# A change to a kernel

A Trainium2 kernel in raw Bass. Each change is traced through the code before it is run; then its result is given, and at the end why.

## The inputs

From the reference program:

~~~python
D_MODEL = 1024
BATCH = 1
SEQ = 256
DEPTH = 2
GRID_W = 64
CTX_LEN = 256
N_HEADS = 8
N_KV_HEADS = 2
HEAD_DIM = 128
Q_PER_KV = N_HEADS // N_KV_HEADS
ROPE_THETA = 10000.0
Q_BLOCK = 128
GLA_HEADS = 4
GLA_DK = D_MODEL // 2 // GLA_HEADS
GLA_DV = D_MODEL // GLA_HEADS
GLA_RANK = 16
GLA_TAU = 16.0
GLA_CHUNK = 64
CONV_CH = D_MODEL
CONV_WIDTH = 31
D_FF = -(-8 * D_MODEL // (3 * 256)) * 256
ALPHA = (2.0 * DEPTH) ** 0.25
BETA = (8.0 * DEPTH) ** -0.25
NORM_EPS = 1e-6
ATT_Q = N_HEADS * HEAD_DIM
ATT_KV = N_KV_HEADS * HEAD_DIM
GLA_K = GLA_HEADS * GLA_DK
GLA_V = GLA_HEADS * GLA_DV
N_BRANCH = 3
MEM_SPLITS = (ATT_KV, ATT_KV, GLA_K, GLA_V, 2 * GLA_RANK)
REST_SPLITS = (ATT_Q, GLA_K, GLA_V, 2 * CONV_CH, N_BRANCH * D_MODEL)
MEM_COLS = sum(MEM_SPLITS)
IN_COLS = MEM_COLS + sum(REST_SPLITS)
D_MIX = D_MODEL
N_MIXERS = 4
D_GROUP = D_MIX // N_MIXERS
MLA_HEADS = 4
MLA_Q_RANK = D_MODEL // 4
MLA_KV_RANK = D_MODEL // 8
MLA_NOPE = 64
MLA_ROPE = 32
CONV_WIDTH_2 = 3
def setup_inputs(seed=0):
    out = dict(first_inputs(seed))
    for name, value in second_inputs(seed + 1).items():
        if name != "x":
            out[name + "_2"] = value
    return out
def setup_inputs(seed=0):
    import zlib
    import numpy as np
    out = dict(_drawn_inputs(seed))
    spreads = {}
    factors = {'ctx': 4.276,
     'c_ctx': 3.286,
     'b_ada': 3.908,
     'q_norm': 38.585,
     'k_norm': 40.969,
     'gla_w_a2': 8.0,
     'gla_b_a': 5.518,
     'gla_norm': 58.639,
     'conv_b_dw': 8.0,
     'conv_ln_g': 35.425,
     'conv_ln_b': 30.262,
     'mla_q_norm_2': 3.652}
    for name, (base, spread) in spreads.items():
        noise = np.random.default_rng([zlib.crc32(name.encode()), seed]).standard_normal(out[name].shape)
        drawn = base * np.exp(spread * noise) if base else spread * noise
        out[name] = jnp.asarray(drawn.astype(out[name].dtype))
    for name, factor in factors.items():
        out[name] = (out[name] * factor).astype(out[name].dtype)
    return out
~~~

## The kernel

This version passes the check below. Parts that the changes do not touch are left out, as marked.

~~~python
import concourse.bass as bass
import numpy as np
from concourse import mybir
from concourse.alu_op_type import AluOpType as ALU
from contextlib import ExitStack
P = 128
D = 1024
KC = D // P
S = 256
QT = S // P
CTX, LAT = 0, 1
DEPTH = 2
EPS = 1e-6
ALPHA = (2.0 * DEPTH) ** 0.25
HEADS, KVH, DH = 8, 2, 128
GH, GDK, GDV, RANK, TAU = 4, 128, 256, 16, 16.0
# ... lines 17 to 63 left out
    def up(self, name, k=1):
        self.of[name] = self.of.get(name, 0) + k
        return self.of[name]
# ... lines 67 to 78 left out
    at = ADA_FIRST if s == CTX else l * sum(ADA_COUNTS[0, LAT])
# ... lines 80 to 101 left out
IDLE = 10
# ... lines 103 to 116 left out
def program(nc, stream, first_in, ada_in, xt_in, cvec_in, vec1_in, vec2_in, glr_in, a2_in, const1_in, const2_in, small2_in, mask_in, out):
# ... lines 118 to 122 left out
    with ExitStack() as ctx:
# ... lines 124 to 138 left out
        M = sb("M", [P, KC, S])
# ... lines 140 to 147 left out
        std = sb("std", [P, 2, S])
        rstd = sb("rstd", [P, S])
        tmp = sb("tmp", [P, S])
# ... lines 151 to 155 left out
        mod = sb("mod", [P, DEPTH, 48, 2])
# ... lines 157 to 172 left out
        K = view(arena, 0, KVH, 2 * S)
# ... lines 174 to 178 left out
        Z = view(arena, 32 * S, 2 * GH, S)
        DL = view(arena, 32 * S, 2, GH, S)
        B = view(arena, 40 * S, 2 * GH, S)
        A = view(arena, 48 * S, GH, QT, S)
        rbuf = s_f32[:, 0:KC, :]
        O = s_f32[:, HALF:HALF + KC, :]
        HAT = O.rearrange("p (h d) t -> p h d t", d=2)
        KT = [s_f32[:, at:at + 2, :].rearrange("p a (b k) -> p (a b) k", k=P) for at in (KC, HALF + KC)]
        Q = view(arena, 16 * S, HEADS, S)
# ... lines 188 to 197 left out
        W = view(arena, 40 * S, KC, S)
# ... lines 199 to 227 left out
        def c1(name):
            at, n = CONST1[name]
            return const1[:, at:at + n]
# ... lines 231 to 233 left out
        def v1(l, name, c=0):
            at = VEC1[name][0] + c
            return vec1[:, l, at:at + 1]
# ... lines 237 to 240 left out
        aux = [ctx.enter_context(nc.psum_tensor(f"aux{i}", [P, 512], F32)) for i in range(4)]
        landed = [sem(f"landed{i}") for i in range(RAW)]
        group_landed = [[sem(f"group_landed{g}_{i}") for i in range(2)] for g in range(len(FIRST_GROUPS))]
        NAMES = ("hi_ready",
# ... lines 245 to 248 left out
                 "params", "vec_landed", "c_landed", "ada_landed", "glu_ready", "x_landed", "b2_landed", "stored",
                 "c_ready",
                 "glr_split",
# ... lines 252 to 258 stand in the diff
                 "row_ready", "spread_done", "qk_normed", "rot_done", "qk_ready",
                 "s_done", "nb_ready", "p_ready", "pn_ready", "pt_done", "pt_ready", "o_done", "o_hi", "o_ready",
                 "ln_ready", "diff_ready", "lev_exp", "lev_ready", "gram_done", "a_copied", "hat_diff", "hat_exp", "hat_ready",
                 "og_ready", "dve_step", "act_step", "pooled_ready", "yb_ready", "fin_ready")
        sems = {name: sem(name) for name in NAMES}
        block = ctx.enter_context(nc.Block())
        class Place:
# ... lines 266 to 271 left out
            def up(self, name, k=1):
                return self.n.up(name, k)
            def now(self, name):
                return self.n.at(name)
# ... lines 276 to 281 left out
        def _(sp):
# ... lines 283 to 304 left out
            sp.dma_start(out, W[:, :, :]).then_inc(sems["stored"], 16)
# ... lines 306 to 308 left out
        def _(pe):
# ... lines 310 to 435 left out
            def mean_chunk(x, k):
                mm = pe.matmul(aux[0][:, 0:S], c1("mean1024"), x[:, k, :], start=k == 0, stop=k == KC - 1)
                if k == KC - 1:
                    mm.then_inc(sems["mean_done"], 1)
            def variance(squares):
                for k in range(KC):
                    if k % 2 == 0:
# ... lines 443 to 457 stand in the diff
                    a, g = h // GROUPS * GROUP, groups[j]
                    mm = pe.matmul(aux[0][g * GROUP:(g + 1) * GROUP, 0:S], c1(name)[:, a:a + GROUP], squares,
                                   start=g not in groups[:j], stop=g not in groups[j + 1:])
                mm.then_inc(sems["var_done"], 1)
            def spread_row(o, h, rows=P):
                r = head_row(h)
                return pe.matmul(o, c1("ident")[0:rows, r:r + 1].broadcast_to([rows, P]), rstd[0:rows, :], start=True, stop=True)
            def rotate(heads, j, q0, r0):
# ... lines 466 to 468 left out
                pe.matmul(aux[3 * (j % 2)][:, 0:S], c1("rot"), heads[j][0], start=True, stop=True).then_inc(sems["rot_done"], 1)
# ... lines 470 to 483 left out
                        mm = pe.transpose(aux[2][:, k * P:(k + 1) * P], p_tile[:, j % 2, k * P:(k + 1) * P], c1("ident"))
# ... lines 485 to 510 left out
            def sum_to_mean():
                pe.matmul(aux[0][:, 0:S], c1("mean1024"), std[:, 1, :], start=True, stop=True).then_inc(sems["mean_done"], 1)
# ... lines 513 to 577 left out
            def gla_memory(l, s):
# ... lines 579 to 582 left out
                pe.wait_ge(sems["x_ready"], n.at("x_ready"))
# ... lines 584 to 589 left out
            def heads_normed(heads, s, beside, run):
                pe.wait_ge(sems["row_ready"], at.up("row_ready"))
                q0, r0 = n.at("qk_normed"), n.at("qk_ready")
                for j in range(len(heads)):
# ... lines 594 to 598 left out
                    if j in beside:
                        run(beside[j])
# ... lines 601 to 607 left out
            for turn, (l, s) in enumerate(PASSES):
                    full = whole(l, s)
                    x = X[:, :, s * S:(s + 1) * S]
                    ready = "h_ready", n.at("h_ready")
                    norm_left = turn > 0 and whole(*PASSES[turn - 1])
                    if turn == 0:
                        for k in range(KC):
# ... lines 615 to 622 stand in the diff
                            first_sums(g, first_ada(g))
                    n.up("h_ready", KC)
                    if not full:
                        dense_together(KVH, ready)
# ... lines 627 to 629 left out
                        variance(M)
                        unit(l, s, ("glr", 0))
                        heads = [(K[:, c, s * S:(s + 1) * S], c) for c in range(KVH)]
                        pe.wait_ge(sems["sq_ready"], at.up("sq_ready"))
# ... lines 634 to 675 left out
                    pe.wait_ge(sems["sq_ready"], at.up("sq_ready"))
# ... lines 677 to 689 left out
                    pe.wait_ge(sems["sq_ready"], at.up("sq_ready"))
# ... lines 691 to 713 left out
                    ready = "s_ready", n.at("s_ready")
# ... lines 715 to 717 left out
                    ready = "h_ready", n.at("h_ready")
                    n.up("h_ready", KC)
                    for c in range(KC):
                        dense(h_hi, h_lo, ready if c == 0 else None)
                        if c == 1 and turn < 2:
                            pe.wait_ge(sems["x_ready"], n.at("x_ready"))
# ... lines 724 to 736 left out
                    if turn == 0:
                        unit(l, s, GLU_SUM[1])
                        variance(M)
                        for u in GLU_VAR:
                            unit(l, s, u)
                        for k in range(KC):
                            pe.wait_ge(sems["x_ready"], at.up("x_ready"))
                            mean_chunk(x, k)
                        for u in GLU_MEAN:
                            unit(l, s, u)
                        variance(M)
                        for u in GLU_VAR2 + GLU_REST:
# ... lines 749 to 771 stand in the diff
                dense(h_hi, h_lo)
                dense(h_hi, h_lo)
                for c in range(12):
                    dense(h_hi, h_lo)
                    if c == 3:
                        pe.wait_ge(sems["sq_ready"], at.up("sq_ready", 2))
                        for k in range(2):
                            mm = pe.matmul(aux[0][:, 0:S], c1("mean256"), gate_buf[:, k, :], start=k == 0, stop=k == 1)
                        mm.then_inc(sems["var_done"], 1)
                        pe.matmul(aux[1][:, 0:S], c1("mean128"), y_buf[:, 0, :], start=True, stop=True).then_inc(sems["var_done"], 1)
# ... lines 782 to 829 left out
                pe.wait_ge(sems["sq_ready"], at.up("sq_ready", 4))
                head_rows([("head256", c // 2, M[:, c, :]) for k in range(2) for c in range(k, KC, 2)])
                keep_clock(IDLE // 2)
# ... lines 833 to 836 left out
                        mm.then_inc(sems["spread_done"], 1)
                ready = "s_ready", n.at("s_ready")
                n.up("s_ready", KC)
# ... lines 840 to 851 stand in the diff
            n = at.n
            def split_to(load):
                while at.split < load:
# ... lines 855 to 870 left out
            def moved(ins):
                ins.then_inc(sems["lin_evac"], 1)
                split_to(at.tile // TILES + SLOTS)
            def step(ins):
                ins.then_inc(sems["act_step"], 1)
                act.wait_ge(sems["act_step"], n.up("act_step"))
            def warm():
                act.activation(small[:, 1, 14:15], c1("alpha")[:, 1:2], ACT.Sqrt)
            def root(b, rows=P, slot=0):
# ... lines 880 to 885 stand in the diff
                        act.wait_ge(sems[ready], at.up(ready))
                    act.activation(dst[:, p:p + 2, :], src[:, p:p + 2, :], ACT.Square).then_inc(sems["sq_ready"], 1)
                    n.up("sq_ready")
            def high_parts(shift=None, src=W, ready="t_ready", dst=h_hi, chunks=range(KC)):
                for c in chunks:
                    if ready:
                        act.wait_ge(sems[ready], at.up(ready))
                    act.activation(dst[:, c, :], src[:, c, :], ACT.Identity if shift else ACT.Copy,
                                                   bias=shift(c) if shift else 0.0).then_inc(sems["hi_part"], 1)
                    n.up("hi_part")
# ... lines 896 to 902 stand in the diff
                    act.wait_ge(sems[count[0]], count[1] + c - 1)
                    squares(x, M, pieces=(c - 3,))
                if c == KC - 1:
                    act.wait_ge(sems[count[0]], count[1] + KC)
                    squares(x, M, pieces=(c - 1,))
# ... lines 908 to 914 stand in the diff
                for c in range(KC):
                    act.wait_ge(sems["t_ready"], at.up("t_ready"))
                    act.activation(x[:, c, :], src[:, c, :], ACT.Identity, bias=v1(l, b, c)).then_inc(sems["x_ready"], 1)
                    n.up("x_ready")
                    if squared:
                        squares_behind(x, c, ("x_ready", x0))
# ... lines 921 to 923 left out
            def residual(gate, ahead=False, fill={}, squared=None, next_high=None):
# ... lines 925 to 946 left out
            def feed_forward(gate, squared=None, gates_left=False, next_high=None):
                for i in range(2):
                    if squared is not None:
                        act.wait_ge(sems["sq_ready"], n.at("sq_ready"))
# ... lines 951 to 977 left out
            def attention(items, scale, p_tile, pt_tile, high, fill, run):
                def soft(j):
# ... lines 980 to 986 left out
                    src = aux[j % 2] if scale is not None else w2["scores"][:, j % 2, :]
                    for g in range(groups):
                        ins = act.activation(p_tile[:, j % 2, g * w:(g + 1) * w], src[:, g * w:(g + 1) * w], ACT.Exp,
                                             scale=1.0 if scale is None else scale, bias=st[:, 2 + g:3 + g],
# ... lines 991 to 1066 left out
            def hat(s, d):
                act.wait_ge(sems["hat_diff"], at.up("hat_diff"))
                act.activation(HAT[:, :, d, :], HAT[:, :, d, :] if s == CTX else B[:, d * GH:(d + 1) * GH, :], ACT.Exp,
                               scale=1.0 / TAU).then_inc(sems["hat_exp"], 1)
                n.up("hat_exp")
            def gates(l):
                for j in range(4):
                    o = arrived(0)
                    for k in range(2):
                        ins = act.activation(Z[:, 2 * j + k, :], o[:, k * S:(k + 1) * S], ACT.Identity,
                                             bias=v1(l, "gla_b_a", 2 * j + k))
                    moved(ins)
            def softplus(l, beside):
# ... lines 1080 to 1084 left out
                for d in range(2):
                    act.activation(B[:, d * GH:(d + 1) * GH, :], B[:, d * GH:(d + 1) * GH, :], ACT.Ln, bias=1.0).then_inc(sems["ln_ready"], 1)
                n.up("ln_ready", 2)
            def gla(l, s):
                fill = gla_steps(l, s)
                for j in range(STEPS):
                    if j < STEPS - 1:
                        act.wait_ge(sems["diff_ready"], at.up("diff_ready"))
                        act.activation(DL[:, j % 2], DL[:, j % 2], ACT.Exp, scale=1.0 / TAU).then_inc(sems["lev_exp"], 1)
# ... lines 1094 to 1100 left out
                act.activation(M[:, :, :], M[:, :, :], ACT.Sigmoid).then_inc(sems["silu_ready"], 1)
                warm()
                for h in range(GH):
# ... lines 1104 to 1106 left out
                    ins = act.activation(gsq[:, 2 * h:2 * h + 2, :], O[:, 2 * h:2 * h + 2, :], ACT.Square)
                ins.then_inc(sems["sq_ready"], 1)
# ... lines 1109 to 1122 left out
            def head(c, t, square=hsq):
                moved(act.activation(t, arrived()[:, 0:S], ACT.Copy))
                act.wait_ge(sems["lin_evac"], at.now("lin_evac"))
                return act.activation(square[c], t, ACT.Square)
            def values(s):
                for tt in range(QT):
                    o = arrived()
                    moved(act.activation(V[:, s * QT + tt, :], o[:, 0:KVH * DH], ACT.Copy))
# ... lines 1131 to 1135 left out
            def first_columns(g):
                c, o = FIRST_GROUPS[g], arrived(0)[:, 0:2 * FIRST_CHUNKS].rearrange("p (c s) -> p c s", s=2)
                act.activation(mod[:, 0, c:c + FIRST_CHUNKS, :], o, ACT.Copy).then_inc(sems["lin_evac"], 1)
            def first_modulated():
# ... lines 1140 to 1146 stand in the diff
                split_to(1)
                high_parts(lambda c: mod[:, 0, c, 0:1], chunks=range(0, 4))
                for g in (2, 3):
# ... lines 1150 to 1152 left out
                high_parts(lambda c: mod[:, 0, c, 0:1], chunks=range(4, KC))
# ... lines 1154 to 1158 left out
            for turn, (l, s) in enumerate(PASSES):
# ... lines 1160 to 1168 left out
                    if not full:
                        warm()
                        squares(early, M, "xc_ready")
                        for c in range(KVH):
                            ins = head(c, K[:, c, s * S:(s + 1) * S], hsq_memory)
                        ins.then_inc(sems["sq_ready"], 1)
# ... lines 1175 to 1220 left out
                    for c in range(HEADS):
                        ins = head(KVH + c, Q[:, c, :])
# ... lines 1223 to 1226 left out
                    ins.then_inc(sems["sq_ready"], 1)
# ... lines 1228 to 1244 left out
                    for c in range(KC):
# ... lines 1246 to 1254 left out
                        if c in (5, 6):
                            for k in range(4 * c - 20, 4 * c - 16):
                                act.wait_ge(sems["t_ready"], at.up("t_ready"))
# ... lines 1258 to 1277 left out
                    if turn == 0:
# ... lines 1279 to 1292 left out
                        root(aux[1])
                        for u in GLU_VAR2[:1]:
                            unit(l, u)
                        high_parts(lambda c: mod[:, l, 24 + c, s:s + 1])
                        for u in GLU_VAR2[1:] + GLU_REST:
                            unit(l, u)
                        feed_forward(lambda c: mod[:, l, 40 + c, s:s + 1], gates_left=True, next_high=next_shift)
                    else:
                        post(l, x, "ln1_b")
                        modulated(l, s, 24)
                        feed_forward(lambda c: mod[:, l, 40 + c, s:s + 1])
                    if turn == 3:
                        post(l, x, "ln2_b", squared=True)
# ... lines 1306 to 1312 stand in the diff
                high_parts()
                def move(dst, rows=(0, P), scale=1.0, tiles=KC):
                    o = arrived(tiles)
                    src = o[rows[0]:rows[1], 0:dst.free_size()]
                    if len(dst.shape) == 3:
                        src = src.rearrange("p (a b) -> p a b", a=dst.shape[1])
                    moved(act.activation(dst, src, ACT.Copy, scale=scale))
# ... lines 1320 to 1325 left out
                act.activation(gate_buf[:, :, :], w2["cq"][:, :, :], ACT.Square).then_inc(sems["sq_ready"], 1)
                n.up("sq_ready")
                act.activation(y_buf[:, 0, :], w2["ckv"][:, 0, :], ACT.Square).then_inc(sems["sq_ready"], 1)
# ... lines 1329 to 1374 left out
        def _(dve):
            at = Place()
            n = at.n
            def step(ins):
                ins.then_inc(sems["dve_step"], 1)
                dve.wait_ge(sems["dve_step"], at.up("dve_step"))
# ... lines 1381 to 1394 left out
            def over(t, k):
                return t.unsqueeze(1).broadcast_to([t.shape[0], k, t.shape[1]])
            def inverse(b, rows=P, slot=0, name="dve_step"):
                dve.wait_ge(sems["std_ready"], at.up("std_ready"))
                r, t, v = rstd[0:rows, :], tmp[0:rows, :], b[0:rows, 0:S]
                step(dve.reciprocal(r, std[0:rows, slot, :]))
                step(dve.scalar_tensor_tensor(t, v, EPS, r, ALU.add, ALU.mult))
                step(dve.scalar_tensor_tensor(t, t, -0.5, r, ALU.mult, ALU.mult))
# ... lines 1403 to 1415 stand in the diff
                hi = high[:, c, :].bitcast(F32)
                if shift:
                    dve.scalar_tensor_tensor(lo[:, c, :], src[:, c, :], shift(c), hi, ALU.add, ALU.subtract).then_inc(sems[name], 1)
                    n.up(name)
# ... lines 1420 to 1436 stand in the diff
                dve.wait_ge(sems["xc_ready"], at.now("xc_ready"))
                for c in range(KC):
                    scale_chunk(buf, g, c, buf, name)
            def post(l, x, g, beside=None):
                centre(x, W)
# ... lines 1442 to 1448 stand in the diff
                dve.tensor_tensor(lo, y, hi.bitcast(F32), ALU.subtract).then_inc(sems[name], 1)
                n.up(name)
            def merge_chunk(c, gate, first=False):
                if first:
                    dve.tensor_tensor(M[:, c, :], gate, y_buf[:, c % 2, :], ALU.mult).then_inc(sems["m_ready"], 1)
                    n.up("m_ready")
                else:
                    step(dve.tensor_tensor(y_buf[:, c % 2, :], gate, y_buf[:, c % 2, :], ALU.mult))
                    dve.tensor_tensor(M[:, c, :], M[:, c, :], y_buf[:, c % 2, :], ALU.add).then_inc(sems["m_ready"], 1)
                    n.up("m_ready")
            def residual(x, alpha, means, early=None):
                for c in range(KC):
                    dve.wait_ge(sems["lin_evac"], evac())
                    dve.scalar_tensor_tensor(x[:, c, :], x[:, c, :], alpha, gate_buf[:, c % 2, :], ALU.mult, ALU.add
                                             ).then_inc(sems["r_ready"], 1)
                    n.up("r_ready")
                    if means and c >= 1:
                        dve.wait_ge(sems["r_ready"], at.now("r_ready"))
                        ins = dve.tensor_tensor(std[:, 1, :], std[:, 1, :] if c > 1 else x[:, 0, :], x[:, c, :], ALU.add)
                        if c < KC - 1:
                            step(ins)
                        else:
                            ins.then_inc(sems["sum_ready"], 1)
# ... lines 1472 to 1474 left out
            def feed_forward(x, scaled, beside=None):
# ... lines 1476 to 1478 left out
                for i in range(2):
# ... lines 1480 to 1485 left out
                    dve.wait_ge(sems["r_ready"], at.now("r_ready"))
                    residual(x, ALPHA if scaled and i == 0 else 1.0, scaled, lambda c: extra(i, "down", c))
                dve.wait_ge(sems["r_ready"], at.now("r_ready"))
            PARTS = 6
            CONV_PIECES, PIECE = KC // 2 * PARTS, (TAPS - 1) // PARTS
            def convolve(l, piece, y0):
                q, part = divmod(piece, PARTS)
                if part == 0:
                    dve.wait_ge(sems["y_ready"], y0 + 2 * q + 2)
                    for c in (2 * q, 2 * q + 1):
                        dve.tensor_scalar(CV[:, c, :], YP[:, c, 0:S], v1(l, "conv_w", c * TAPS), v1(l, "conv_b", c),
                                          ALU.mult, ALU.add).then_inc(sems["dve_step"], 1)
                        n.up("dve_step")
                for tap in range(1 + part * PIECE, 1 + (part + 1) * PIECE):
                    for c in (2 * q, 2 * q + 1):
                        dve.wait_ge(sems["dve_step"], n.at("dve_step") - 1)
                        dve.scalar_tensor_tensor(CV[:, c, :], YP[:, c, tap:tap + S], v1(l, "conv_w", c * TAPS + tap), CV[:, c, :],
                                                 ALU.mult, ALU.add).then_inc(sems["dve_step"], 1)
                        n.up("dve_step")
            def attention(items, scale, p_tile, high, fill, run):
                def top(j):
                    groups, bias, sink, qk_scale, _ = items[j]
                    dve.wait_ge(sems["s_done"], at.up("s_done"))
                    st = small[:, j % 2, :]
                    src = aux[j % 2][:, :]
                    if scale is None:
                        src = w2["scores"][:, j % 2, :]
                        step(dve.scalar_tensor_tensor(src, aux[j % 2][:, :], qk_scale, bias, ALU.mult, ALU.add))
                    step(dve.reduce_max(st[:, 0:groups], src.rearrange("p (g k) -> p g k", g=groups), AXX))
                    if sink is not None:
                        dve.tensor_scalar(st[:, 2:2 + groups], st[:, 0:groups], sink, -1.0, ALU.max, ALU.mult).then_inc(sems["nb_ready"], 1)
                        n.up("nb_ready")
                    else:
                        dve.tensor_scalar(st[:, 2:2 + groups], st[:, 0:groups], -1.0 if scale is None else -scale, None, ALU.mult).then_inc(sems["nb_ready"], 1)
                        n.up("nb_ready")
                def normalise(j):
# ... lines 1522 to 1528 left out
                    for g in range(groups):
                        p = p_tile[:, j % 2, g * w:(g + 1) * w]
                        ins = dve.tensor_scalar(p, p, st[:, 6 + g:7 + g], None, ALU.mult)
# ... lines 1532 to 1574 left out
            def hat_differences(s, d):
                if s == CTX:
                    a = S - 1 if d == 0 else 0
                    b = B[:, d * GH:(d + 1) * GH, :]
                    ins = dve.tensor_tensor(HAT[:, :, d, :], b[:, :, a:a + 1].broadcast_to([P, GH, S]), b, ALU.subtract)
                else:
                    ins = dve.tensor_copy(small[:, 0, 13 + d:14 + d], B[:, 0, 0:1])
# ... lines 1582 to 1587 left out
            def scans(beside=None):
                for d in range(2):
# ... lines 1590 to 1592 left out
                    for h in range(GH):
                        src, dst = Z[:, d * GH + h, :], B[:, d * GH + h, :]
                        if d == 1:
                            src, dst = src[:, ::-1], dst[:, ::-1]
                        ins = dve.tensor_tensor_scan(dst, src, src, 0.0, ALU.add, ALU.bypass)
# ... lines 1598 to 1600 left out
            def gla(l, s):
# ... lines 1602 to 1623 left out
                def decay(j):
# ... lines 1625 to 1630 left out
                    dve.tensor_tensor(dr, dr, qr if d == 0 else kr, ALU.mult).then_inc(sems["lev_ready"], 1)
                    n.up("lev_ready")
                def place(j):
# ... lines 1634 to 1640 left out
                    dve.wait_ge(sems["a_copied"], at.now("a_copied"))
                    for kt in range(QT):
                        ins = dve.copy_predicated(A[:, :, kt, kt * P:(kt + 1) * P], over(masks[:, j - 2, :], GH),
                                                  pair[kt][:, :].rearrange("p (h q) -> p h q", h=GH))
                    ins.then_inc(sems["a_copied"], 1)
# ... lines 1646 to 1664 left out
            def gla_memory(l, s):
                evac(4 + len(MEMORY_UNITS[:2]))
                scans(lambda c: unit(l, MEMORY_UNITS[2:][c]))
                dve.wait_ge(sems["x_ready"], n.at("x_ready"))
# ... lines 1669 to 1672 left out
                centre(X[:, :, S:2 * S], early)
                scaled(early, lambda k: mod[:, l, 8 + k, LAT:LAT + 1], "early_ready")
                modulation()
# ... lines 1676 to 1682 stand in the diff
                pending.extend((0, c, 4) for c in range(8, 12))
# ... lines 1684 to 1690 stand in the diff
                lows(1)
                pending.extend((0, c, 6) for c in range(4, 8))
# ... lines 1693 to 1699 stand in the diff
                n.up("lin_evac", 2 * len(FIRST_GROUPS))
                dve.wait_ge(sems["params"], PARAMS)
                dve.wait_ge(sems["glr_split"], at.up("glr_split"))
                dve.tensor_tensor(wglr_lo[:, :], wglr[:, :], wglr_hi[:, :].bitcast(F32), ALU.subtract).then_inc(sems["glr_split"], 1)
                lows(RAW)
                step(dve.tensor_copy(masks[:, :, :], stage[:, :, :]))
            for turn, (l, s) in enumerate(PASSES):
# ... lines 1707 to 1710 left out
                    elif turn > 1:
                        for c in range(KC):
                            low_part(c, lambda c: mod[:, l, c, s:s + 1], early)
# ... lines 1714 to 1716 left out
                    def heads_normed(heads, beside):
                        base = n.at("qk_normed")
                        def normed(j):
                            t, name = heads[j]
                            dve.wait_ge(sems["spread_done"], at.up("spread_done"))
                            dve.scalar_tensor_tensor(t, t, v1(l, name), aux[1 + j % 2][:, 0:S], ALU.mult, ALU.mult).then_inc(sems["qk_normed"], 1)
                            n.up("qk_normed")
                        def rotated(j):
# ... lines 1725 to 1729 left out
                            dve.tensor_tensor(t, t, tmp[:, :], ALU.add).then_inc(sems["qk_ready"], 1)
                            n.up("qk_ready")
                            dve.wait_ge(sems["qk_ready"], at.now("qk_ready"))
# ... lines 1733 to 1756 left out
                    for c in range(KC):
# ... lines 1758 to 1761 left out
                        dve.tensor_tensor(y, y, gate_buf[:, c % 2, :], ALU.mult).then_inc(sems["y_ready"], 1)
# ... lines 1763 to 1855 left out
                            dve.wait_ge(sems["xc_ready"], at.now("xc_ready"))
# ... lines 1857 to 1866 left out
                    for c in range(KC):
                        dve.wait_ge(sems["lin_evac"], evac())
                        merge_chunk(c, gbuf[:, c, :])
                        dve.wait_ge(sems["m_ready"], at.now("m_ready"))
                        both_parts(h_hi[:, c, :], h_lo[:, c, :], M[:, c, :], "h_ready")
                    if turn < 2:
                        nl, ns = PASSES[turn + 1]
                        next_shift = lambda c: mod[:, nl, c, ns:ns + 1]
                        def early_norm(c):
# ... lines 1876 to 1881 left out
                            if turn == 0 and c in (4, 5):
                                dve.wait_ge(sems["xc_ready"], at.now("xc_ready"))
# ... lines 1884 to 1894 left out
                    if turn == 0:
# ... lines 1896 to 1905 left out
                        dve.wait_ge(sems["x_ready"], at.up("x_ready", KC))
# ... lines 1907 to 1911 left out
                        dve.wait_ge(sems["xc_ready"], at.now("xc_ready"))
# ... lines 1913 to 1917 left out
                        def next_pass(i, part, c):
                            if (i, part, c) == (0, "up", 0):
                                dve.memset(YP[:, :, 0:PAD], 0.0)
                                step(dve.memset(YP[:, :, PAD + S:2 * PAD + S], 0.0))
                                dve.wait_ge(sems["glu_ready"], 1)
                            elif i == 0 and part == "up" and c <= KC:
                                y = YP[:, c - 1, PAD:PAD + S]
                                dve.tensor_tensor(y, y, CV[:, c - 1, :], ALU.mult).then_inc(sems["y_ready"], 1)
# ... lines 1926 to 1931 left out
                    else:
                        modulation()
                        modulated(l, x, s, 24, 32)
                        feed_forward(x, True)
                    if turn == 3:
                        post(l, x, "ln2_g")
# ... lines 1938 to 1945 stand in the diff
                step(dve.memset(w2["up"][:, :, 0:16], 0.0))
                lows_for(8)
                inverse(aux[0], slot=0)
                for c in range(2):
                    ins = dve.scalar_tensor_tensor(w2["cq"][:, c, :], w2["cq"][:, c, :], v2(l, "q_norm", c), rstd[:, :], ALU.mult, ALU.mult)
                ins.then_inc(sems["qk_normed"], 1)
                n.up("qk_normed")
                dve.wait_ge(sems["qk_normed"], at.now("qk_normed"))
                lows_for(9)
                inverse(aux[1], slot=1)
                dve.scalar_tensor_tensor(w2["ckv"][:, 0, :], w2["ckv"][:, 0, :], v2(l, "kv_norm"), rstd[:, :], ALU.mult, ALU.mult).then_inc(sems["qk_normed"], 1)
# ... lines 1957 to 1966 left out
                for i, window in enumerate(POOLS):
                    c, r = i // 2, 64 * (i % 2)
                    ins = dve.tensor_tensor(w2["pooled"][r:r + 64, c, :], w2[f"p{window}"][r:r + 64, c, 16:], ic[r:r + 64, c, :], ALU.mult)
# ... lines 1970 to 1979 left out
                dve.tensor_tensor(w2["mx"][:, 2:4, :], w2["uc"][:, :, :], w2["gb"][:, :, :], ALU.mult).then_inc(sems["yb_ready"], 1)
# ... lines 1981 to 1987 left out
                dve.tensor_tensor(w2["kh"][NOPE:QK, :, :], over(kr, MH), over(tmp[NOPE:QK, :], MH), ALU.add).then_inc(sems["qk_ready"], 1)
                n.up("qk_ready")
                dve.wait_ge(sems["qk_ready"], at.now("qk_ready"))
                for h in range(MH):
# ... lines 1992 to 1995 left out
                    dve.tensor_tensor(q, q, t, ALU.add).then_inc(sems["qk_ready"], 1)
                    n.up("qk_ready")
                    dve.wait_ge(sems["qk_ready"], at.now("qk_ready"))
# ... lines 1999 to 2007 left out
                dve.wait_ge(sems["yb_ready"], at.now("yb_ready"))
                inverse(aux[0], name="row_ready")
                dve.wait_ge(sems["spread_done"], at.up("spread_done", 2))
                for c in range(KC):
                    g, y = c // 2, w2["mx"][:, c, :]
                    dve.scalar_tensor_tensor(y, y, v2(l, "mix_norm", c), aux[1 + g // 2][:, g % 2 * S:g % 2 * S + S],
                                             ALU.mult, ALU.mult).then_inc(sems["t_ready"], 1)
                    n.up("t_ready")
                    if c >= 1:
                        low_part(c - 1, None, w2["mx"], s_hi, s_lo, "s_ready")
                low_part(KC - 1, None, w2["mx"], s_hi, s_lo, "s_ready")
                residual(x, 1.0, False)
# ... lines 2020 to 2029 stand in the diff
    k, m = w.shape
    return w.reshape(k // P, P, m // P, P).transpose(2, 0, 1, 3)
# ... lines 2032 to 2037 left out
    both = [tiles(w["w_ada"]).reshape(ADA_CHUNKS, KC, P, P).transpose(0, 2, 1, 3) for w in layers]
    return np.stack([both[l][c] for _, (l, c) in ADA_LATER])
def half_tiles(gate, up, down):
    both, parts, cut = paired(gate, up), [], HALF * P
# ... lines 2042 to 2071 left out
    cq, ckv, kr, gb, gc, uc, up, qs, ks, vs = np.split(
        w["w_in"], np.cumsum([256, 128, 32, 256, 256, 256, 256, 256, 128]), axis=1)
# ... lines 2074 to 2162 left out
    both = np.concatenate([x["ctx"][0], x["x"][0]], 0)
# ... lines 2164 to 2186 left out
~~~

## The check

Each version is built for the chip and then run in the instruction-level simulator with its race detector on. The run must end, and the outputs must be finite and agree with the reference within bounds. A version can fail by a data race, a semaphore race, a deadlock, NaN or inf, wrong values, a read of memory that it has not written, or a refusal by the build. The simulator fills memory that was never written with NaN and refuses most reads of bytes that still belong to an earlier tile. The race detector takes semaphore waits and drains, with what follows from them, as order. Queue order serves between TensorE's matmuls and transposes, except in the row-tile case below; on another engine it does not order a compute instruction's write after an earlier compute instruction's read, whatever the distance. It also counts as data races, when nothing orders them, two engines on one PSUM bank and 32-partition quadrant, reads included; two matmuls from different row tiles of one tiling mode into one bank and quadrant; and two Pool instructions in which different Q7 cores both read or both write the same 16 partitions, the cores being counted from each operand's start partition. A wait on an engine's compute instruction covers its earlier compute instructions. Most reads of SBUF or PSUM bytes last written under another tensor's name are refused, padding included.

## Change 1, to the kernel above

~~~diff
--- before.py
+++ after.py
@@ -252,7 +252,7 @@
                  "silu_ready",
                  "sum_ready",
                  "x_ready", "r_ready",
-                 "mean_done", "xc_ready", "sq_ready", "var_done", "std_ready",
+                 "col_ready", "col_spread", "mean_done", "xc_ready", "sq_ready", "var_done", "std_ready",
                  "t_ready", "early_ready", "hi_part", "h_ready",
                  "y_ready", "conv_done", "sigmoid_ready", "m_ready",
                  "s_ready",
@@ -443,15 +443,22 @@
                         pe.wait_ge(sems["sq_ready"], at.up("sq_ready"))
                     mm = pe.matmul(aux[1][:, 0:S], c1("mean1024"), squares[:, k, :], start=k == 0, stop=k == KC - 1)
                 mm.then_inc(sems["var_done"], 1)
+            def variance_columns(squares):
+                for k in range(KC):
+                    if k % 2 == 0:
+                        pe.wait_ge(sems["sq_ready"], at.up("sq_ready"))
+                    for tt in range(QT):
+                        mm = pe.matmul(aux[1][:, S + tt:S + tt + 1], squares[:, k, tt * P:(tt + 1) * P], c1("mean1024")[:, 0:1],
+                                       start=k == tt == 0, stop=k == KC - 1, skip_group_check=True)
+                mm.then_inc(sems["var_done"], 1)
+            def spread_columns():
+                pe.wait_ge(sems["col_ready"], at.up("col_ready"))
+                for tt in range(QT):
+                    mm = pe.matmul(aux[1][:, tt * P:(tt + 1) * P], rstd[:, tt:tt + 1].broadcast_to([P, P]), c1("ident"), start=True, stop=True)
+                mm.then_inc(sems["col_spread"], 1)
             def keep_clock(k):
                 for _ in range(k):
                     pe.matmul(aux[3][:, 0:S], c1("mean1024"), const1[:, 0:S], start=True, stop=True)
-            def layernorm(x, ready=None):
-                for k in range(KC):
-                    if ready:
-                        pe.wait_ge(sems[ready], at.up(ready))
-                    mean_chunk(x, k)
-                variance(M)
             def head_rows(chunks):
                 groups = [h % GROUPS for _, h, _ in chunks]
                 for j, (name, h, squares) in enumerate(chunks):
@@ -615,8 +622,9 @@
                             mean_chunk(x, k)
                         pe.wait_ge(sems["c_ready"], at.up("c_ready"))
                         first = first_ada(0)
-                        variance(M)
+                        variance_columns(M)
                         second = first_ada(1)
+                        spread_columns()
                         first_sums(0, first)
                         first_sums(1, second)
                         for g in (2, 3):
@@ -749,23 +757,36 @@
                             unit(l, s, u)
                     else:
                         keep_clock(IDLE // 2)
-                        variance(M)
+                        variance_columns(M)
+                        keep_clock(2)
+                        spread_columns()
                         keep_clock(IDLE // 2)
-                        layernorm(x, "x_ready")
-                        keep_clock(IDLE)
+                        for k in range(KC):
+                            pe.wait_ge(sems["x_ready"], at.up("x_ready"))
+                            mean_chunk(x, k)
+                        keep_clock(IDLE // 2)
+                        variance_columns(M)
+                        keep_clock(2)
+                        spread_columns()
+                        keep_clock(IDLE // 2)
                     n.up("h_ready", KC)
                     feed_forward()
                     if turn == 3:
                         pe.wait_ge(sems["sum_ready"], n.at("sum_ready"))
                         sum_to_mean()
-                        variance(M)
+                        keep_clock(IDLE // 2)
+                        variance_columns(M)
+                        keep_clock(2)
+                        spread_columns()
                         keep_clock(IDLE)
                     n.up("x_ready", KC)
             x = X[:, :, S:2 * S]
             pe.wait_ge(sems["b2_landed"], 32)
             for l in range(DEPTH):
-                variance(M)
-                keep_clock(IDLE)
+                variance_columns(M)
+                keep_clock(2)
+                spread_columns()
+                keep_clock(IDLE // 2)
                 ready = "h_ready", n.at("h_ready")
                 n.up("h_ready", KC)
                 dense_together(2, ready)
@@ -840,12 +861,15 @@
                 for c in range(KC):
                     dense(s_hi, s_lo, ready if c == 0 else None)
                 n.up("r_ready", KC)
-                variance(M)
-                keep_clock(IDLE)
+                variance_columns(M)
+                keep_clock(2)
+                spread_columns()
+                keep_clock(IDLE // 2)
                 n.up("h_ready", KC)
                 feed_forward()
                 n.up("sq_ready", KC // 2)
-            variance(M)
+            variance_columns(M)
+            spread_columns()
         @block.scalar
         def _(act):
             at = Place()
@@ -880,6 +904,10 @@
                 act.wait_ge(sems["var_done"], at.up("var_done"))
                 act.activation(std[0:rows, slot, :], b[0:rows, 0:S], ACT.Sqrt, bias=EPS).then_inc(sems["std_ready"], 1)
                 n.up("std_ready")
+            def root_columns():
+                act.wait_ge(sems["var_done"], at.up("var_done"))
+                act.activation(std[:, 0, 0:QT], aux[1][:, S:S + QT], ACT.Sqrt, bias=EPS).then_inc(sems["std_ready"], 1)
+                n.up("std_ready")
             def squares(src, dst, ready=None, pieces=range(0, KC, 2)):
                 for p in pieces:
                     if ready:
@@ -896,7 +924,7 @@
             def modulated(l, s, shift):
                 warm()
                 squares(W, M, "xc_ready")
-                root(aux[1])
+                root_columns()
                 high_parts(lambda c: mod[:, l, shift + c, s:s + 1])
             def squares_behind(x, c, count):
                 if c % 2 and c >= 3:
@@ -908,7 +936,7 @@
             def post(l, x, b, squared=False):
                 warm()
                 squares(W, M, "xc_ready")
-                root(aux[1])
+                root_columns()
                 shifted(l, x, b, squared=squared)
             def shifted(l, x, b, src=W, squared=False):
                 x0 = n.at("x_ready")
@@ -1140,7 +1168,7 @@
                 warm()
                 squares(W, M, "xc_ready")
                 first_part(0)
-                root(aux[1])
+                root_columns()
                 first_part(1)
                 first_columns(0)
                 first_columns(1)
@@ -1306,7 +1334,7 @@
             x = X[:, :, S:2 * S]
             def rms():
                 warm()
-                root(aux[1])
+                root_columns()
             act.wait_ge(sems["b2_landed"], 32)
             for l in range(DEPTH):
                 rms()
@@ -1403,13 +1431,22 @@
                 dve.scalar_tensor_tensor(r, t, 1.5, r, ALU.add, ALU.mult).then_inc(sems[name], 1)
                 n.up(name)
                 dve.wait_ge(sems[name], at.now(name))
+            def inverse_columns():
+                dve.wait_ge(sems["std_ready"], at.up("std_ready"))
+                r, t, v = rstd[:, 0:QT], tmp[:, 0:QT], aux[1][:, S:S + QT]
+                step(dve.reciprocal(r, std[:, 0, 0:QT]))
+                step(dve.scalar_tensor_tensor(t, v, EPS, r, ALU.add, ALU.mult))
+                step(dve.scalar_tensor_tensor(t, t, -0.5, r, ALU.mult, ALU.mult))
+                dve.scalar_tensor_tensor(r, t, 1.5, r, ALU.add, ALU.mult).then_inc(sems["col_ready"], 1)
+                dve.wait_ge(sems["col_spread"], at.up("col_spread"))
+                return aux[1][:, 0:S]
             def centre(src, dst):
                 dve.wait_ge(sems["mean_done"], at.up("mean_done"))
                 for p in range(0, KC, 2):
                     dve.tensor_tensor(dst[:, p:p + 2, :], src[:, p:p + 2, :], over(aux[0][:, 0:S], 2), ALU.subtract).then_inc(sems["xc_ready"], 1)
                     n.up("xc_ready")
-            def scale_chunk(src, g, c, dst=W, name="t_ready"):
-                dve.scalar_tensor_tensor(dst[:, c, :], src[:, c, :], g(c), rstd[:, :], ALU.mult, ALU.mult).then_inc(sems[name], 1)
+            def scale_chunk(src, g, c, dst=W, name="t_ready", by=rstd[:, :]):
+                dve.scalar_tensor_tensor(dst[:, c, :], src[:, c, :], g(c), by, ALU.mult, ALU.mult).then_inc(sems[name], 1)
                 n.up(name)
             def low_part(c, shift, src=W, high=h_hi, lo=h_lo, name="h_ready"):
                 dve.wait_ge(sems["hi_part"], at.up("hi_part"))
@@ -1420,17 +1457,17 @@
                 else:
                     dve.tensor_tensor(lo[:, c, :], src[:, c, :], hi, ALU.subtract).then_inc(sems[name], 1)
                     n.up(name)
-            def to_h(src, g, shift):
+            def to_h(src, g, shift, by=rstd[:, :]):
                 for c in range(KC):
-                    scale_chunk(src, g, c)
+                    scale_chunk(src, g, c, by=by)
                     if c >= 1:
                         low_part(c - 1, shift)
                 low_part(KC - 1, shift)
             def modulated(l, x, s, shift, scale):
                 centre(x, W)
-                inverse(aux[1])
+                by = inverse_columns()
                 dve.wait_ge(sems["xc_ready"], at.now("xc_ready"))
-                to_h(W, lambda c: mod[:, l, scale + c, s:s + 1], lambda c: mod[:, l, shift + c, s:s + 1])
+                to_h(W, lambda c: mod[:, l, scale + c, s:s + 1], lambda c: mod[:, l, shift + c, s:s + 1], by)
             def scaled(buf, g, name="t_ready", inverted=False):
                 if not inverted:
                     inverse(aux[1])
@@ -1442,7 +1479,10 @@
                 if beside:
                     beside()
                     dve.wait_ge(sems["early_ready"], at.now("early_ready"))
-                scaled(W, lambda c: v1(l, g, c))
+                by = inverse_columns()
+                dve.wait_ge(sems["xc_ready"], at.now("xc_ready"))
+                for c in range(KC):
+                    scale_chunk(W, lambda c: v1(l, g, c), c, by=by)
                 dve.wait_ge(sems["x_ready"], at.up("x_ready", KC))
             def both_parts(hi, lo, y, name):
                 step(dve.tensor_copy(hi, y))
@@ -1676,7 +1716,7 @@
                 n.up("lin_evac", len(STATE_UNITS))
             def first_modulated():
                 centre(X[:, :, 0:S], W)
-                inverse(aux[1])
+                by = inverse_columns()
                 dve.wait_ge(sems["vec_landed"], 16)
                 shift, scale = lambda c: mod[:, 0, c, 0:1], lambda c: mod[:, 0, 8 + c, 0:1]
                 pending.extend((0, c, 3) for c in range(0, 4))
@@ -1684,7 +1724,7 @@
                 modulation()
                 dve.wait_ge(sems["xc_ready"], at.now("xc_ready"))
                 for c in range(0, 4):
-                    scale_chunk(W, scale, c)
+                    scale_chunk(W, scale, c, by=by)
                     if c >= 1:
                         low_part(c - 1, shift)
                 low_part(3, shift)
@@ -1693,7 +1733,7 @@
                 pending.extend((0, c, 8) for c in range(12, 16))
                 modulation()
                 for c in range(4, KC):
-                    scale_chunk(W, scale, c)
+                    scale_chunk(W, scale, c, by=by)
                 lows(2)
                 for c in range(4, KC):
                     low_part(c, shift)
@@ -1938,8 +1978,8 @@
             x = X[:, :, S:2 * S]
             dve.wait_ge(sems["b2_landed"], 32)
             def rms(g):
-                inverse(aux[1])
-                to_h(x, g, None)
+                by = inverse_columns()
+                to_h(x, g, None, by)
             for l in range(DEPTH):
                 rms(lambda c: v2(l, "attn_norm", c))
                 dve.memset(w2["zp"][:, :, 0:2], 0.0)
@@ -2020,10 +2060,10 @@
                 dve.wait_ge(sems["r_ready"], at.now("r_ready"))
                 rms(lambda c: v2(l, "ffn_norm", c))
                 feed_forward(x, False)
-            inverse(aux[1])
+            by = inverse_columns()
             for c in range(KC):
                 g = vec2[:, DEPTH * N_VEC2 + c:DEPTH * N_VEC2 + c + 1]
-                ins = dve.scalar_tensor_tensor(W[:, c, :], x[:, c, :], g, rstd[:, :], ALU.mult, ALU.mult)
+                ins = dve.scalar_tensor_tensor(W[:, c, :], x[:, c, :], g, by, ALU.mult, ALU.mult)
             ins.then_inc(sems["fin_ready"], 1)
             n.up("fin_ready")
 def tiles(w):
~~~

### Trace

1. The hunks in diff order.
 - Names: semaphores `col_ready` and `col_spread` are added.
 - PE: `variance_columns` writes `aux[1]` columns 256 and 257, and `spread_columns` writes `aux[1]` columns 0..255. `layernorm` is removed.
 - PE turn 0: the first variance becomes columns, with the spread after `first_ada(1)`.
 - PE else branch: two column variances, each followed by a spread. The x_ready waits of `layernorm` are written inline.
 - PE turn 3, both layers' norms and the last norm: columns plus spread, with `keep_clock` on `aux[3]`.
 - ACT: `root_columns` reads `aux[1][:, 256:258]` and writes `std[:, 0, 0:2]`. It is used in `modulated`, `post`, the first norm and `rms`.
 - DVE: `inverse_columns` uses `rstd[:, 0:2]` and `tmp[:, 0:2]` and returns `aux[1][:, 0:S]`. `scale_chunk` and `to_h` take `by`. The callers are `modulated`, `post`, `first_modulated`, `rms` and the last scaling.

2. Is the column variance arithmetically right? The stationary operand is `squares[:, k, tt*P:(tt+1)*P]`, 128x128, and the moving operand is one column of `mean1024`. The output is [128,1], one token per partition. `start=k == tt == 0` is true only at k=0, tt=0. That clears the bits of the whole bank. At k=0, tt=1 the bit of column 257 is clear, so it overwrites. At k=1..7 both columns add. The Trainium skill's PSUM page names this idiom: `first_mm` only on the first matmul in the bank, groups on disjoint columns. The sums are right.

3. Does the spread restore a row? The stationary element [k, m] is `rstd[k, tt]`, and the moving operand is the identity. So out[m, n] = rstd[n, tt], placed at column tt*128+n. Both matmuls start, and neither accumulates, so the second clearing of bits loses nothing. The broadcast stationary operand has the same form as the one in `spread_row`.

4. Operands on DVE: `scale_chunk` has in0 in SBUF, in1 = `aux[1][:, 0:S]` in PSUM and a pointer scalar. That is one tensor from PSUM, which is legal. In `inverse_columns`, v is in PSUM and r in SBUF, also legal.

5. Order inside the handshake. ACT's root waits `var_done`, and DVE waits `std_ready`. The `step` after the op that reads v completes before `col_ready` can rise, so PE's spread follows every read of columns 256..257. The last op writes `rstd` and increments `col_ready`. PE waits on it, then increments `col_spread`, and DVE waits on that. The two counts rise by one per call on each side. No race here.

6. Can turn 0 deadlock? DVE now stops in `inverse_columns` until PE passes `first_ada(1)`. ACT issues `root_columns` before `first_part(1)`, and `first_part(1)` does not sit behind any shown wait on DVE's later work. The body of `first_ada` is left out, so its banks and waits cannot be read. The printed lines show no cycle.

7. Do row and column forms match at each site? The turn-0 pair of `variance(M)` and the non-full pass keep rows. There ACT's printed `root(aux[1])` and DVE's `scaled` with `inverse(aux[1])` stay rows as well. In the else branch ACT's `post` and `modulated` are columns, like PE. DVE's ln1 call is left out. For `post` with `beside`, the wait on `early_ready` still stands before `rstd` is overwritten.

8. The new lifetime: earlier, `scale_chunk` read `rstd` in SBUF. Now DVE reads bank `aux[1]` through all eight chunks. Who writes `aux[1]` next, and after what wait?
 - Else branch, ln1: PE waits for all eight `x_ready` before the second `variance_columns`. The eighth `x_ready` follows the eighth `t_ready`, so the DVE reads are over.
 - Else branch, modulated: `feed_forward` follows on `h_ready`. Its banks are left out.
 - RMS in the layers: the next squares come only well behind `h_ready` 8.
 - Turn 3, ln2: needs its own step.

9. Turn 3, ln2. DVE `post` runs `for c in range(KC): scale_chunk(W, ..., c, by=by)`, c = 0..7, each reading `aux[1][:, 0:256]` and raising `t_ready`. ACT runs `post(l, x, "ln2_b", squared=True)`. Its `shifted` waits `t_ready` chunk by chunk and calls `squares_behind`.
 - c=0, 1, 2: no squares.
 - c=3: the condition `c % 2 and c >= 3` holds. ACT has waited for `t_ready` of chunk 3, waits `x_ready` >= x0+2, and squares piece 0, raising `sq_ready` once.
 - c=5: piece 2. c=7: pieces 4 and 6.

 PE, after ln2's spread, issues `keep_clock(IDLE)` into `aux[3]`, makes `n.up("x_ready", KC)` (a count, not a wait), waits `b2_landed`, then enters `variance_columns(M)` for l=0. At k=0 it waits for one `sq_ready` and issues the matmul with start into `aux[1][:, 256:257]`.

10. Is DVE finished with the bank by then? That first `sq_ready` implies `t_ready` for chunks 0..3 only. Chunks 4..7 of DVE's scaling still have to read `aux[1][:, 0:256]` on all partitions. PE holds no wait on `t_ready` or on the last `x_ready` there. The second `sq_ready` (c=5) covers chunks to 5, so chunks 6 and 7 are still free of order against k=2. Different columns do not help: the skill's PSUM page says two engines on one bank and quadrant collide even at disjoint columns. `b2_landed` comes from DMA and `keep_clock` is no order. Nothing closes this.

11. Remaining: the last norm. `variance_columns(M)` and `spread_columns()` end PE's program, and DVE reads `by` with no later writer of `aux[1]`. Clean. Dropping `keep_clock` counts touches only `aux[3]`.

12. Weighing: arithmetic, operand rules and semaphore counts hold. The missing order of step 10 is in the printed lines of all three engines and exists on every schedule: PE's write of bank `aux[1]` for the first RMS variance against DVE's reads of that bank for ln2 chunks 4..7. The forecast is a data race, as a PSUM bank conflict at the end of turn 3. A hidden clash in turn 0 would most likely be of the same kind.

Verdict before the run: it fails with a data race (chance of passing: 6 in 100).

### Result

The version failed with a data race.

~~~text
PsumBankConflict: PSUM bank conflict (core 0): PE WRITE(aux1) and the earlier DVE READ(aux1) both use PSUM bank 5, partitions 0-31, and nothing orders them: the earlier instruction is DVE instruction #3002 and engine PE is only synchronized with DVE instructions through #2998.
Prior Instruction I-34395 : DVE TensorScalarPtr out=[dt.float32@arena_set+12032:[[18944, 128], [1, 256]]] in=[dt.float32@arena_set+12032:[[18944, 128], [1, 256]], dt.float32@vec1_set+471:[[728, 128], [1, 1]], dt.float32@aux1_set:[[512, 128], [1, 256]]] op0=AluOpType.mult reverse0=False op1=AluOpType.mult reverse1=False apply_transpose=False is_tensor_scalar_addr=False is_scalar_tensor_tensor=True is_tensor_tensor_scan=False negate_second_output=False  update:S[t_ready]++1
Current Instruction I-17552 :  PE Matmult wait:S[sq_ready]>=72 out=[dt.float32@aux1_set+256:[[512, 128], [1, 1]]] in=[dt.float32@const1_set+128:[[1284, 128], [1, 1]], dt.float32@M_set:[[2048, 128], [1, 128]]] start_tensor_calc=True stop_tensor_calc=False tile_size=(128, 128) tile_position=(0, 0) 
~~~

## Trying a fix

Step 10 found this fault. The message's PE write, waiting `sq_ready` >= 72, is the first layer's start into `aux1_set+256`. DVE #3002 is ln2's chunk 7, since 12032 = 40*256 + 7*256, and #2998 fits chunk 3. PE needs ln2's eighth `x_ready`.

~~~diff
--- before.py
+++ after.py
@@ -783,4 +783,5 @@
             x = X[:, :, S:2 * S]
             pe.wait_ge(sems["b2_landed"], 32)
+            pe.wait_ge(sems["x_ready"], n.at("x_ready"))
             for l in range(DEPTH):
                 variance_columns(M)
~~~

The turn already adds KC to PE's count, so the wait names ln2's eighth `x_ready`. ACT raises it only after the eighth `t_ready`, which follows DVE's last read of `aux[1]`. ACT needs nothing further from PE to get there, so no cycle arises. A wrong count would deadlock, but ln1 and `gla_memory` use the same count. The layer norms, not yet reached, could hide a second fault; there `h_ready` covers the scaling reads. The weight is on a pass. Chance of passing: 89 in 100.

The patched version passed the check.

The run confirms the cause and cures the fault; the patched version was not run on a chip. The wait supplies the missing order: the eighth `x_ready` follows DVE's last read. It gives up the overlap of the first layer's variance matmuls with ln2's later chunks; change 1 stays whole. The try says that a wrong count would deadlock; that holds only for one too high, while one too low could leave the race. That the layer norms are covered by `h_ready` rests partly on left-out lines.

## Why change 1 failed

The deciding rule is the Trainium skill's PSUM page: two engines in one bank and quadrant collide even at disjoint columns, giving status 1004 and mostly wrong data for the reader. A chip would be harmed whenever the accesses overlap in time; how often they do is not run.

The passing kernel read `rstd[:, :]` in SBUF there. DVE's only reads of `aux[1]` ended in `inverse`, before chunk 0, and the first `sq_ready` covered them.

The trace in hindsight. Steps 9 and 10 decided it, and both hold. Step 8 leaned on left-out lines for `feed_forward` and the RMS layers, and step 6 on the unseen body of `first_ada`. The patched version passed with its column forms on `aux[1]` unchanged at those places, so the checker found no race or deadlock there; the trace named no second fault. Step 1 puts `keep_clock` at the last norm too, where the diff has none; nothing turned on it.

To carry over. When a change makes a loop read its scale factor from PSUM instead of SBUF, find the next access by another engine, read or write, to that bank in the same 32-partition quadrants, and check that it is ordered after the loop's last read, not just after an early chunk, whatever columns it touches.
